# A change to a kernel

A Trainium2 kernel in raw Bass. Each change is traced through the code before it is run; then its result is given, and at the end why.

## The inputs

From the reference program:

~~~python
D_MODEL = 1024
BATCH = 1
SEQ = 512
DEPTH = 2
N_MIXERS = 3
ROPE_THETA = 500000.0
NORM_EPS = 1e-6
BLOCK = 128
NEG_INF = -1e30
SWA_HEADS = 16
SWA_KV_HEADS = 4
SWA_HEAD_DIM = D_MODEL // SWA_HEADS
SWA_GROUP = SWA_HEADS // SWA_KV_HEADS
SWA_WINDOW = 128
SWA_ROT = SWA_HEAD_DIM // 4
RWKV_HEAD_DIM = 64
RWKV_HEADS = D_MODEL // RWKV_HEAD_DIM
RWKV_DECAY_LORA = 64
RWKV_A_LORA = 64
RWKV_GATE_LORA = 160
RWKV_GN_EPS = 64e-5
MLA_HEADS = 16
MLA_NOPE = 64
MLA_ROPE = 32
MLA_V = 64
MLA_Q_LORA = 384
MLA_KV_LORA = 256
FFN_DIM = 2816
CONV_WIDTH = 3
F32 = jnp.float32
DEPTH_2 = 1
N_MEM = 256
A_HEADS = 4
A_HEAD_DIM = 64
A_V_DIM = 2 * A_HEAD_DIM
B_GROUPS = ((128, 1), (512, 4), (2048, 16))
B_HEADS_PER_GROUP = 4
B_HEAD_DIM = 128
C_HEADS = 4
C_HEAD_DIM = 128
N_BRANCHES = 3
BRANCH_WIDTH = 512
D_FF = -(-8 * D_MODEL // (3 * 256)) * 256
Q_BLOCK = 128
EPS = 1e-6
ALIBI_MAX_BIAS = 8.0
A_QK_COLS = A_HEADS * 2 * A_HEAD_DIM
A_V_COLS = A_HEADS * A_V_DIM
D_IN = sum(IN_SIZES)
def setup_inputs(seed=0):
    out = dict(first_inputs(seed))
    for name, value in second_inputs(seed + 1).items():
        if name != "x":
            out[name + "_2"] = value
    return out
def setup_inputs(seed=0):
    import zlib
    import numpy as np
    out = dict(_drawn_inputs(seed))
    spreads = {}
    factors = {'swa_q_gain': 6.419,
     'swa_k_gain': 5.587,
     'swa_sinks': 8.0,
     'rwkv_w1': 4.434,
     'rwkv_w2': 4.402,
     'rwkv_lnx_b': 7.229,
     'norm_mix_2': 4.928,
     'b_gate_2': 8.0,
     'a_q_norm_2': 8.0,
     'a_k_norm_2': 8.0,
     'a_lambda_q2_2': 44.368,
     'a_lambda_k2_2': 200.0,
     'a_subln_2': 29.43,
     'b_q_norm_2': 8.0,
     'b_k_norm_2': 8.0,
     'mem_norm_2': 8.0,
     'c_q_norm_2': 8.0,
     'c_k_norm_2': 8.0,
     'norm_ffn_2': 5.373}
    for name, (base, spread) in spreads.items():
        noise = np.random.default_rng([zlib.crc32(name.encode()), seed]).standard_normal(out[name].shape)
        drawn = base * np.exp(spread * noise) if base else spread * noise
        out[name] = __import__('jax').numpy.asarray(drawn.astype(out[name].dtype))
    for name, factor in factors.items():
        out[name] = (out[name] * factor).astype(out[name].dtype)
    return out
~~~

## The kernel

This version passes the check below. Parts that the changes do not touch are left out, as marked.

~~~python
import math
from contextlib import ExitStack
import numpy as np
import concourse.bass as bass
from concourse import mybir
F32 = mybir.dt.float32
F32R = mybir.dt.float32r
ALU = mybir.AluOpType
ACT = mybir.ActivationFunctionType
AX = mybir.AxisListType
P = 128
T = 512
D = 1024
KT = D // P
TT = T // P
# ... lines 16 to 19 left out
PIECE = 8 * P
RING = 5
SPLITS = 3
# ... lines 23 to 39 left out
def tile_table():
    s = [("swa_q", KT)] * 8 + [("swa_k", KT)] * 4 + [("swa_v", KT)] * 2 + [("swa_o", KT)] * KT
    s += [("up0", KT)] * (2 * FT) + [("down0", FT)] * KT
    s += [("rw_v", KT)] * 8 + [("rw_w1", KT)] + [("rw_r", KT)] * 8 + [("rw_a1", KT)] + [("rw_k", KT)] * 8 + \
        [("rw_g1", KT)] * 2 + [("rw_o", KT)] * KT
    s += [("up1", KT)] * (2 * FT) + [("down1", FT)] * KT
    s += [("a_q", KT)] * 4 + [("a_k", KT)] * 4 + [("a_v", KT)] * 4 + [("mix0", KT), ("mix0", 4)] * KT
    for h in range(4):
        s += [(f"b_q{h}", KT)] * 3 + [(f"b_k{h}", KT)] * 3 + [(f"b_v{h}", KT)] * 3
    s += [("mix1", KT), ("mix1", 4)] * KT
    s += [("c_k", KT)] * 4 + [("c_v", KT)] * 4 + [("c_q", KT)] * 4 + [("mix2", KT), ("mix2", 4)] * KT
    s += [("out", KT)] * KT
    s += [("up2", KT)] * (2 * FT) + [("down2", FT)] * KT
    return s
# ... lines 54 to 78 left out
    before, upto = [], []
# ... lines 80 to 83 left out
    after = [np.where(half_ == q, i > t, i < t) for q in range(2)]
# ... lines 85 to 98 left out
CONST_SETS = [["ident", "ones", "blk", "half"], ["perm", "cos", "sin", "band"],
              ["lane_mask", "diag", "diag_t", "merge", "eye64", "reset"], ["dist", "dist0", "dist1", "dist2"]]
CONST_W = {"ident": P, "ones": P, "blk": P, "half": 2, "perm": P, "cos": T, "sin": T, "band": 3 * P,
           "lane_mask": 6 * 64, "diag": P, "diag_t": P, "merge": 2 * P, "eye64": 64, "reset": T,
           "dist": 896, "dist0": 896, "dist1": 896, "dist2": 896}
CONST_SIZE = [sum(CONST_W[n] for n in s) for s in CONST_SETS]
# ... lines 105 to 108 left out
        self.sem, self.names, self.n = sem, list(names), 0
        self.index = {n: i for i, n in enumerate(self.names)}
    def inc(self, ins, name):
        assert self.names[self.n % len(self.names)] == name, (name, self.names[self.n % len(self.names)])
        ins.then_inc(self.sem, 1)
        self.n += 1
    def wait(self, eng, j, name):
        eng.wait_ge(self.sem, j * len(self.names) + self.index[name] + 1)
# ... lines 117 to 119 left out
def build(nc, ctx, x_in, mem_in, w_in, vec_in, row_in, const_in, small_in, x_spill, out):
    sems = {}
    def sem(name):
        if name not in sems:
            sems[name] = ctx.enter_context(nc.semaphore(name))
        return sems[name]
# ... lines 126 to 134 left out
    def at(off, *dims):
        n = int(np.prod(dims))
        assert off + n <= TOTAL, off + n
        v = arena[:, off:off + n]
        if len(dims) == 1:
            return v
        if len(dims) == 2:
            return v.rearrange("p (a b) -> p a b", a=dims[0])
        return v.rearrange("p (a b c) -> p a b c", a=dims[0], b=dims[1])
    n_pairs = [0]
    def pair(off, tiles, cols):
        out_ = []
        assert off + 2 * tiles * cols <= TOTAL, off
        for i in range(tiles):
            n_pairs[0] += 1
            out_.append([nc.alloc_sbuf_tensor_at(f"{part}{n_pairs[0]}", [P, cols], F32R,
                                                 offset=start + 4 * (off + (2 * i + j) * cols))[:, :]
                         for j, part in enumerate(("high", "low"))])
        return out_
    XAT = take(KT * T)
    xT = at(XAT, KT, T)
    ring = [at(take(PIECE), PIECE) for _ in range(RING)]
    wsplit = pair(take(2 * SPLITS * PIECE), SPLITS, PIECE)
# ... lines 158 to 161 left out
    BASE = top[0]
# ... lines 163 to 165 left out
    def const(which, name):
        off = 0
# ... lines 168 to 177 left out
    def vcol(name, i=0):
        return vec[:, VEC[name] + i:VEC[name] + i + 1]
    banks = ctx.enter_context(nc.psum_tensor("banks", [P, 8 * 512], F32))
    psum = [banks[:, 512 * i:512 * i + 512] for i in range(8)]
# ... lines 182 to 190 left out
    sinkm = tiny[:, 88:92]
# ... lines 192 to 199 stand in the diff
        for _, n in cut(kts):
            pieces_of[-1].append(len(pieces))
            pieces.append((off, n * P))
            off += n * P * P
    release = {}
    piece_done = sem("piece_done")
    ring_full = [sem(f"ring_full{i}") for i in range(RING)]
    w_high = sem("weights_high")
    w_low = sem("weights_low")
    copied = sem("copied")
    phase_end = sem("phase_end")
    def bank_of(t):
        return psum[t % LIN_BANKS]
    def wait_bank(pe, t):
        if t - LIN_BANKS in release:
            s, v = release[t - LIN_BANKS]
            pe.wait_ge(s, v)
    def wait_tile(eng, t):
        eng.wait_ge(piece_done, pieces_of[t][-1] + 1)
    def split_high(act, w):
# ... lines 220 to 225 left out
        act.activation(wsplit[w % SPLITS][0][:, 0:n], ring[w % RING][:, 0:n], ACT.Copy).then_inc(w_high, 1)
    def split_low(pool, w):
        if w >= len(pieces):
            return
        pool.wait_ge(w_high, w + 1)
# ... lines 231 to 237 stand in the diff
    units = {}
    def unit_list():
        out_ = []
        def add(ph, **k):
# ... lines 242 to 245 left out
        for h in range(4):
            for qb in range(TT):
                for g in range(3):
                    r = (1, 2, 4)[g]
                    lo, hi = max(0, qb - r), min(TT - 1, qb + r)
# ... lines 251 to 279 left out
    F = Mem()
    o = BASE + 2 * KT * T
    F.hid = pair(o, FT, T); o += 2 * FT * T
    F.sg = at(o, 2, 512); o += 1024
    F.stmp = at(o, 2, 512); o += 1024
    assert o <= NORM, o
    F.acc = at(NORM, 4, 512)
# ... lines 287 to 325 left out
    for name, h0 in hn.items():
        for i, t in enumerate(tiles_of.get(name, [])):
            release[t] = (HN_Q, h0 + i + 1)
# ... lines 329 to 335 stand in the diff
            nv += len(tiles_of[name])
        for t in tiles_of[name]:
            nco += 1
            release[t] = (copied, nco)
    v_turned, v_moved = sem("values_turned"), sem("values_moved")
# ... lines 341 to 355 left out
        release[t] = (hid_ready, 2 * FT + n // 2 + 1) if n % 2 else (glu_gate, n // 2 + 1)
# ... lines 357 to 369 left out
    kp_full = sem("kp_full")
    TURN0 = {"a_o": 0, "b_o": 4, "c_o": 8}
    OUT_BANK = {"a_o": 5, "b_o": 2, "c_o": 2}
    x_saved, x_back = sem("x_saved"), sem("x_back")
# ... lines 374 to 384 left out
    PAIRS = [(i, qb, max(0, qb - 1), min(TT - 1, qb + 1) - max(0, qb - 1) + 1) for i in range(8) for qb in range(TT)]
    DIFFS = [(h, qb) for h in range(4) for qb in range(TT)]
    two_of = lambda v, s: v[:, 2 * s:2 * s + 2]
    bias_ready = sem("bias_ready")
# ... lines 389 to 395 stand in the diff
    for name, n, source, v0 in [("tok0", 8, N_H, 0), ("swa_o", 8, None, 0), ("ch0", 8, N_H, 8), ("hid0", FT, hid_ready, 0),
                                ("xv", 48, xv_ready, 0), ("z", 8, z_ready, 0), ("ch1", 8, N_H, 24),
# ... lines 398 to 400 left out
        SG[name] = (ns, source, v0)
        ns += n
    def act_split(act, name, i, src, dst):
        s0, source, v0 = SG[name]
        if source is not None:
            act.wait_ge(source, v0 + i + 1)
        act.activation(dst[0], src((s0 + i) % 2), ACT.Copy).then_inc(act_high, 1)
    def dve_split(dve, name, i, src, dst):
        s0 = SG[name][0]
        dve.wait_ge(act_high, s0 + i + 1)
        dve.tensor_tensor(dst[1], src((s0 + i) % 2), dst[0].bitcast(F32), ALU.subtract).then_inc(act_low, 1)
    def dve_free(dve, name, i):
        if SG[name][0] + i >= 2:
            dve.wait_ge(act_low, SG[name][0] + i - 1)
    def wait_split(pe, name, i):
        pe.wait_ge(act_low, SG[name][0] + i + 1)
    def linker(eng, s):
        n = [0]
        def link(ins):
            n[0] += 1
            ins.then_inc(s, 1)
            eng.wait_ge(s, n[0])
        return link
    o = BASE
    R = Mem()
    R.k = at(XAT, KT, T)
    R.h = at(o, KT, T); R.xx = at(o + KT * T, KT, T)
    o += 2 * KT * T
    R.r = at(o, KT, T); o += KT * T
    R.v = at(o, TT, D); o += TT * D
    R.w1h = at(o, T); o += T
    R.a1h = at(o, T); o += T
    R.g1h = at(o, 2, T); o += 2 * T
    R.xv = [pair(o, KT, T), pair(o + 2 * KT * T, KT, T)]
    o += 4 * KT * T
    R.stmp = at(o, 2, T); o += 2 * T
    R.vt = at(o, T); o += T
    assert o <= TOTAL, o
    o = BASE
    R.w2 = [at(o + 2 * P * i, 2, P) for i in range(2)]
    o += 4 * P
    kp_rw = at(o, CONST_SIZE[2]); o += CONST_SIZE[2]
# ... lines 443 to 446 left out
    CORE = o
    R.AR, R.BK = [], []
# ... lines 449 to 451 left out
    R.Y = [[at(o + 1024 * i + 512 * d, TT, 2, C) for d in range(2)] for i in range(2)]; o += 2048
    R.AM = [at(o + 768 * i, 2, 2, 3 * C) for i in range(2)]; o += 2 * 768
    R.TK = [at(o + 768 * i, 2, 384) for i in range(2)]; o += 2 * 768
    R.U = [at(o + 256 * i, 2, 2, C) for i in range(2)]; o += 512
    R.D = at(o, 2, 2, C); o += 256
    R.NM = at(o, 2, 3, P); o += 768
    R.P2 = at(o, 2, 2, P); o += 512
    R.P4 = at(o, 2, 2, P); o += 512
    R.X = at(o, 2, C); o += P
    R.SA = at(o, 2, C); o += P
    R.S = at(o, 2, C); o += P
    R.sum = at(o, 2, C); o += P
    R.bp, R.zt = at(o, T), at(o + T, T); o += 2 * T
    R.F = [at(o + 16 * i, 2 * NC) for i in range(2)]; o += 32
# ... lines 466 to 488 stand in the diff
    INV_ACT = two("S1", "S2", "S3", "T", "Q1", "Q2")
    INV_DVE = two("DT", "D", "M", "U2", "U3", "U4", "U5", "U6")
    INV_POOL = two("U1")
    SEQ_PE, SEQ_ACT, SEQ_DVE = ["R", "SA", "S", "Y"], ["SA", "Y"], ["X", "S"]
# ... lines 493 to 499 stand in the diff
    ITERS = KT * TT
    PI, PJ, PX, PP = psum[0:2], psum[2:4], psum[4:6], psum[6:8]
    both_x, both_p = (banks[:, 1024 * k:1024 * k + 1024].rearrange("p (h b) -> p h b", h=2) for k in (2, 3))
    hf = lambda i: slice(64 * i, 64 * i + 64)
    def lane(c, q, p):
        d = p ^ q
# ... lines 506 to 524 stand in the diff
        def lora(j, n, bank):
            d = int(n[2])
            src, i = (R.w1h, 0) if n[:2] == "sw" else (R.a1h, 1)
            pe.wait_ge(w2_full[j % 2], 16 * (j // 2 + 1))
            rp.inc(pe.matmul(bank, R.w2[j % 2][hf(d), i, :], src[hf(d), :], start=True, stop=True), n)
        def bonus(j, bank):
            bd.wait(pe, j, "rkk")
# ... lines 532 to 537 stand in the diff
                src = R.bp[:, t * P:(t + 1) * P] if n == "bt" else R.Y[j % 2][0][:, t, :, :].rearrange("p a b -> p (a b)")
                mm = pe.transpose(bank[:, t * P:(t + 1) * P], src, ident)
            op.inc(mm, n)
        def aux(i, q):
            j, slot = i // TT, 2 * (i % TT) + q
            bank = PP[1]
            if slot == 0 and j + 1 < KT:
                ss(j + 1, bank)
            elif 1 <= slot <= 4 and j + 1 < KT:
                lora(j + 1, PRE_PE[slot], bank)
            elif slot == 5:
# ... lines 549 to 554 stand in the diff
                rd.wait(pe, j + 1, "mx")
            elif 1 <= slot <= 4 and j + 1 < KT:
# ... lines 557 to 566 stand in the diff
            if c == 0:
                rd.wait(pe, j, "AR1")
                rg.wait(pe, j, "BK1")
            if i:
                a2.wait(pe, i - 1, "Q2_1")
# ... lines 572 to 667 left out
        def advance_state(it, q):
# ... lines 669 to 679 left out
            for h in range(2):
# ... lines 681 to 683 left out
                if last and h == 0:
# ... lines 685 to 693 stand in the diff
                scores(i)
# ... lines 695 to 717 left out
            if off:
                aux(i, 1)
                for h in range(2):
# ... lines 721 to 726 stand in the diff
                for h in range(2):
                    merge(i, h, 2)
                for h in range(2):
                    grow(i, h, 6)
# ... lines 731 to 746 stand in the diff
                "rw_g1": lambda k: (R.g1h[:, 0, :], P) if k == 0 else (R.g1h[0:32, 1, :], 32)}
        funcs = {"rw_w1": ACT.Tanh, "rw_g1": ACT.Sigmoid}
        def high(i, kt):
            if i >= 2:
                wait_tile(act, tiles_of[VARIANTS[i - 2][0]][-1])
# ... lines 752 to 773 stand in the diff
            link(act.activation(rn, rn, ACT.Ln, bias=ZB, scale=2.0 ** 40))
            ra.inc(act.activation(rn, rn, ACT.Exp, bias=LNB, scale=-0.5), "rn")
        def sigmoid(j, n, bank):
            d = int(n[2])
            dst, bias = (sw, "w0") if n[:2] == "sw" else (sa, "a0")
            rp.wait(act, j, n)
            if j:
                rg.wait(act, j - 1, "BK1")
            ra.inc(act.activation(dst[d], bank, ACT.Sigmoid, bias=vcol(bias, 8 * d + j)), n)
            if n == "sa1":
                act.preload_act_table_set("natural_log_exp_and_others")
        def factor(j, n):
# ... lines 786 to 799 left out
        def rstd(j):
            od.wait(act, j, "var")
            link(act.activation(R.v8, R.v8, ACT.Ln, bias=GNEPS, scale=1.0 / 64))
            oa.inc(act.activation(R.v8, R.v8, ACT.Exp, bias=ZB, scale=-0.5), "rstd")
# ... lines 804 to 818 stand in the diff
            more = j + 1 < KT
            def ev(name, h, dst, n):
                p2.wait(act, i, f"{name}_{h}")
                a2.inc(act.activation(dst, PJ[h][:, 0:n], ACT.Copy), f"{name}_{h}")
            def solved(q):
                pc.wait(act, 2 * (i - 1) + q, "SA")
# ... lines 825 to 861 left out
# ... lines 862 to 867 stand in the diff
                    factor(j + 1, "ei1")
# ... lines 869 to 877 left out
            if off:
                if c == 2 and more:
                    factor(j + 1, "ei0")
                for h in range(2):
# ... lines 882 to 895 stand in the diff
        for kt in range(1, KT, 2):
# ... lines 897 to 899 left out
# ... lines 900 to 917 stand in the diff
            ra.wait(pool, j, f"sa{d}")
            rd.wait(pool, j, "kkn")
            if j:
                bd.wait(pool, j - 1, "rkk")
# ... lines 922 to 924 left out
        def b_k(j, d):
            ra.wait(pool, j, f"ei{d}")
            rg.wait(pool, j, f"kd{d}")
            pool.tensor_tensor(R.BK[j % 2][d][0], sa[d], ei[d], ALU.mult)
            rg.inc(pool.tensor_tensor(R.BK[j % 2][d][1], kdd[d], ei[d], ALU.mult), f"BK{d}")
# ... lines 930 to 939 stand in the diff
            if c == 0 and j + 2 < KT:
                rp.wait(pool, j, "sa1")
                load_w2(j + 2)
            for h in range(2):
                d2.wait(pool, i, f"D_{h}")
                g2.inc(pool.tensor_tensor(R.U[i % 2][:, h, :, :], R.D[:, h, :, :],
# ... lines 946 to 951 stand in the diff
                k_a(j + 1, 1)
            if c == 3 and more:
# ... lines 954 to 961 stand in the diff
# ... lines 962 to 966 left out
        def low(n_):
            dve_split(dve, "xv", n_, lambda p: R.stmp[:, p, :], R.xv[n_ // KT % 2][n_ % KT])
        for i, (name, mu) in enumerate(VARIANTS):
            for kt in range(KT):
# ... lines 971 to 976 left out
                dve.scalar_tensor_tensor(R.stmp[:, (SG["xv"][0] + n_) % 2, :], R.xx[:, kt, :], vcol("mu", 8 * mu + kt), h[:, kt, :],
# ... lines 978 to 990 stand in the diff
        below = kp_rw[:, below:below + 3 * P].rearrange("p (m b) -> p m b", m=3)
# ... lines 992 to 994 left out
        def floor_k(j, bank):
            rp.wait(dve, j, "ss")
            rd.inc(dve.tensor_scalar(rn, bank, 1e-24, None, ALU.max), "mx")
# ... lines 998 to 1020 left out
        def a_(j, d):
            ra.wait(dve, j, f"ea{d}")
# ... lines 1023 to 1025 left out
        def rkk(j):
            rg.wait(dve, j, "kds")
            bd.inc(dve.scalar_tensor_tensor(bprod, R.r[:, j, :], vcol("r_k", j), kdd[0], ALU.mult, ALU.mult), "rkk")
# ... lines 1029 to 1034 stand in the diff
            v4 = R.v[:, :, j * P:(j + 1) * P].rearrange("p t (h d) -> p t h d", h=2)
            b4 = R.bon[j % 2].rearrange("p (t h) -> p t h", t=TT).unsqueeze(3).to_broadcast([P, TT, 2, 64])
            bd.wait(dve, j, "bon")
            od.inc(dve.tensor_tensor(R.bp.rearrange("p (t h d) -> p t h d", t=TT, h=2), v4, b4, ALU.mult), "bp")
        def y_mean(j):
            ac.wait(dve, 2 * (TT * j + TT - 1) + 1, "Y")
            od.inc(dve.tensor_tensor(y8(j, 0), y8(j, 0), y8(j, 1), ALU.add), "ysum")
# ... lines 1042 to 1050 left out
            od.inc(dve.tensor_reduce(R.v8, y8(j, 1), AX.X, ALU.add), "var")
        def y_normed(j):
            oa.wait(dve, j, "rstd")
            od.inc(dve.tensor_tensor(y8(j, 0), y8(j, 0), bc(R.v8), ALU.mult), "yn")
# ... lines 1055 to 1073 stand in the diff
            at_ = (c, slot)
# ... lines 1075 to 1100 left out
            elif at_ == (2, "U4"):
                if more:
                    chunk_sums(j + 1, 1)
# ... lines 1104 to 1112 stand in the diff
                a_(j + 1, 0)
# ... lines 1114 to 1119 left out
            elif at_ == (3, "U5") and prev:
# ... lines 1121 to 1126 stand in the diff
            more = j + 1 < KT
            def add_u(s):
                for h in range(2):
                    p2.wait(dve, i, f"U{s}_{h}")
# ... lines 1131 to 1146 left out
                dc.inc(dve.tensor_tensor(R.S, R.sum, f, ALU.mult), "S")
# ... lines 1148 to 1170 left out
                spread(i, "U4")
# ... lines 1172 to 1177 stand in the diff
            if seq:
# ... lines 1179 to 1183 left out
        y_average(KT - 1)
# ... lines 1185 to 1201 stand in the diff
        for q in range(4):
            sp.dma_start(xT[:, 2 * q:2 * q + 2, :], x_in[:, 2 * q * T:(2 * q + 2) * T].rearrange("p (k t) -> p k t", k=2)) \
              .then_inc(x_loaded[q], 16)
        for n, (off_, w) in enumerate(pieces):
            if n >= RING:
                sp.wait_ge(w_low, n - RING + 1)
# ... lines 1208 to 1215 left out
    def _(pe):
        def tile(t, rhs, gate=None, mid=None):
            wait_bank(pe, t)
            for p, (b0, n) in zip(pieces_of[t], cut(kts_of[t])):
                pe.wait_ge(w_low, p + 1)
                hi, lo = wsplit[p % SPLITS]
                for b in range(n):
# ... lines 1223 to 1231 left out
                    if b == n - 1:
                        mm.then_inc(piece_done, 1)
                    if mid and kt == kts_of[t] // 2:
                        mid()
# ... lines 1236 to 1241 stand in the diff
            if H >= 2:
# ... lines 1243 to 1251 left out
        def turn_values(name, f, src):
            v0, c0 = VT[name]
            v = v0 + f
            pe.wait_ge(copied, c0 + f + 1)
            if v >= 2:
                pe.wait_ge(v_moved, v - 1)
            if f < 2 and name in ("b_v1", "b_v2", "b_v3"):
                pe.wait_ge(AT_D, units["b" + str(int(name[-1]) - 1)][-1]["G"] + 1)
            for q in range(src.shape[-1] // P):
                mm = pe.transpose(psum[6 + v % 2][:, q * P:(q + 1) * P], src[:, q * P:(q + 1) * P], ident)
            mm.then_inc(v_turned, 1)
        def project(names, rhs, gate=None):
            seq = [(name, f, t, N_MEM if name in ("c_k", "c_v") else T) for name in names
                   for f, t in enumerate(tiles_of[name])]
            def small(i):
                if 1 <= i <= len(seq):
                    name, f, _, width = seq[i - 1]
# ... lines 1269 to 1283 left out
        def attend(ph):
            us = units[ph]
            L = LAG[ph]
# ... lines 1287 to 1405 left out
        def turn_out(name, src, n, after=None):
# ... lines 1407 to 1426 left out
        project(["swa_q", "swa_k", "swa_v"], lambda name: h_split, gate=lambda kt: wait_split(pe, "tok0", kt))
        attend_swa()
        fm("swa_o", h_split, gate=lambda kt: wait_split(pe, "swa_o", kt))
        norm("ch0")
        ffn(0)
# ... lines 1432 to 1438 stand in the diff
        project(["a_q", "a_k", "a_v"], lambda name: h_split, gate=lambda kt: wait_split(pe, "mix", kt))
# ... lines 1440 to 1459 left out
        project(["c_k", "c_v", "c_q"], lambda name: h_split if name == "c_q" else (lambda kt: B.memn[kt]),
                gate=lambda kt: wait_split(pe, "mem", kt))
# ... lines 1462 to 1469 left out
    def _(act):
        link = linker(act, act_chain)
        def advance(t):
            for p in pieces_of[t]:
                split_high(act, p + SPLITS)
# ... lines 1475 to 1496 left out
        def copy_tiles(name, dst, func=ACT.Copy, only=None, buffers=2):
            for k, t in enumerate(tiles_of[name]):
                if only is not None and k != only:
                    continue
                wait_tile(act, t)
                if name in VT:
                    v = VT[name][0] + k
                    if v >= buffers:
                        act.wait_ge(v_turned, v - buffers + 1)
                d, m = dst(k)
                act.activation(d, bank_of(t)[0:m, 0:d.shape[-1]], func).then_inc(copied, 1)
                advance(t)
# ... lines 1509 to 1536 left out
        def attend(ph):
            us = units[ph]
            L = LAG[ph]
# ... lines 1540 to 1661 left out
        copy_tiles("swa_v", lambda k: (M.pts[:, (VT["swa_v"][0] + k) % 2, :], P))
# ... lines 1663 to 1670 left out
        stream_tiles("rw_o", "ch1")
# ... lines 1672 to 1735 left out
    def _(pool):
        link = linker(pool, pool_chain)
        def add_square(name, j, width=T):
# ... lines 1739 to 1746 left out
                pool.tensor_copy(a, s).then_inc(N_ACC, 1)
# ... lines 1748 to 1758 stand in the diff
                    add_square(norm_name, j - 1)
# ... lines 1760 to 1769 left out
        advance("up0")
# ... lines 1771 to 1779 stand in the diff
        dist0 = sum(CONST_SIZE[:3])
        pool.wait_ge(act_low, SG["mix"][0] + KT)
        pool.dma_start(B.dist, const_in[:, dist0:dist0 + 896]).then_inc(kp_full, 16)
        pool.wait_ge(kp_full, 16 * (N_KP + 1))
# ... lines 1784 to 1811 left out
    def _(dve):
        link = linker(dve, dve_chain)
# ... lines 1814 to 1856 left out
        def move_values(name, dst, only=None):
            for f in range(len(tiles_of[name])):
                if only is not None and f != only:
                    continue
                v = VT[name][0] + f
                dve.wait_ge(v_turned, v + 1)
                d = dst(f)
                dve.tensor_copy(d, psum[6 + v % 2][:, 0:d.shape[1] * P].rearrange("p (a b) -> p a b", b=P)).then_inc(v_moved, 1)
# ... lines 1865 to 1871 left out
        def attend(ph):
            us = units[ph]
            L = LAG[ph]
# ... lines 1875 to 1984 left out
            def low(i):
                dve_split(dve, f"hid{L}", i, lambda p: F.stmp[:, p, :], F.hid[i])
# ... lines 1987 to 2057 left out
            def low(f):
                dve_split(dve, "mixed", f, lambda p: B.stmp[:, p, :], B.mixed[f])
# ... lines 2060 to 2103 left out
    def fm(w, tiles):
        s.extend(_fm(w, tiles))
# ... lines 2106 to 2108 left out
        fm(down, [t(i) for i in range(KT)])
# ... lines 2110 to 2113 left out
    fm(w, [t(i) for i in range(8)])
    fm(w, [np.concatenate([np.arange(1024 + 64 * h, 1088 + 64 * h)] * 2) for h in range(4)])
    fm(w, [t(i, 1280) for i in range(2)])
    fm(a["swa_w_o"][0], [t(i) for i in range(KT)])
    conv_ffn(0)
    both = lambda n: np.concatenate([a[n][0][0], a[n][0][1]], axis=1)
# ... lines 2120 to 2133 left out
    fm(w, [t(i) for i in range(12)])
# ... lines 2135 to 2140 left out
    fm(w, [t(i, 6144) for i in range(4)])
# ... lines 2142 to 2181 left out
    spill = nc.dram_tensor("x_spill", (P, KT * T), F32, kind="Internal").ap()
# ... lines 2183 to 2186 left out
~~~

## The check

Each version is built for the chip and then run in the instruction-level simulator with its race detector on. The run must end, and the outputs must be finite and agree with the reference within bounds. A version can fail by a data race, a semaphore race, a deadlock, NaN or inf, wrong values, a read of memory that it has not written, or a refusal by the build. The simulator fills memory that was never written with NaN and refuses most reads of bytes that still belong to an earlier tile.

## Change 1, to the kernel above

~~~diff
--- before.py
+++ after.py
@@ -192,8 +192,15 @@
     first_inv = tiny[:, 92:101]
     tiles_of, kts_of, pieces_of = {}, [], []
     pieces = []
+    stored = {}
     off = 0
     for name, kts in tile_table():
+        stored.setdefault(name, []).append(off)
+        off += kts * P * P
+    swapped = {"rw_r": "rw_k", "rw_k": "rw_r"}
+    for name, kts in tile_table():
+        name = swapped.get(name, name)
+        off = stored[name].pop(0)
         tiles_of.setdefault(name, []).append(len(kts_of))
         kts_of.append(kts)
         pieces_of.append([])
@@ -231,7 +238,7 @@
         n = pieces[w][1]
         hi, lo = wsplit[w % SPLITS]
         pool.tensor_tensor(lo[:, 0:n], ring[w % RING][:, 0:n], hi[:, 0:n].bitcast(F32), ALU.subtract).then_inc(w_low, 1)
-    BARRIERS = ["rwkv", "core", "gate"]
+    BARRIERS = ["rwkv"]
     def barrier(eng, phase):
         eng.drain().then_inc(phase_end, 1)
         eng.wait_ge(phase_end, 4 * (BARRIERS.index(phase) + 1))
@@ -329,7 +336,7 @@
     nco = 0
     VT = {}
     nv = 0
-    for name in ["swa_v", "rw_v", "rw_w1", "rw_r", "rw_a1", "rw_k", "rw_g1", "a_v"] + \
+    for name in ["swa_v", "rw_v", "rw_w1", "rw_k", "rw_a1", "rw_r", "rw_g1", "a_v"] + \
             [f"b_v{h}" for h in range(4)] + ["c_v"]:
         if "_v" in name:
             VT[name] = (nv, nco)
@@ -389,7 +396,7 @@
     turned = sem("out_turned")
     turned_out = sem("out_copied")
     dve_chain, act_chain, pool_chain = sem("dve_chain"), sem("act_chain"), sem("pool_chain")
-    xv_ready, z_ready = sem("xv_ready"), sem("z_ready")
+    xv_ready, z_ready = sem("xv_ready"), sem("core_gate_dve")
     act_high, act_low = sem("acts_high"), sem("acts_low")
     SG = {}
     ns = 0
@@ -466,23 +473,26 @@
     R.E, R.cc, R.dd = at(o, 2, NC), at(o + 16, 2, NC), at(o + 32, 2, NC); o += 48
     R.bon = [at(o + 8 * i, 8) for i in range(2)]; o += 16
     R.m8, R.v8 = at(o, 8), at(o + 8, 8); o += 16
+    g2_slot = at(o, 2, P); o += 2 * P
     assert o <= TOTAL, o
-    R.g2 = at(CORE, 2, D)
-    R.z = pair(CORE + 2 * D, KT, T)
-    R.ztmp = at(CORE + 2 * D + 2 * KT * T, 2, T)
+    TMP = BASE + 4 * P + CONST_SIZE[2]
+    R.g2 = [g2_slot] * (KT - 1) + [at(TMP + 512 * 11, 2, P)]
+    R.z = pair(CORE, 4, T) + pair(TMP, 2, T) + pair(TMP + 6 * 512, 2, T)
     sw, sa, kdd = tmp[0:2], tmp[2:4], tmp[4:6]
     rn, kkn = tmp[6], tmp[7]
     er, bprod = tmp[8:10], tmp[10]
     G = [tmp[11], rn]
     ea, ei = [sw[0], rn], [tmp[11], sw[1]]
-    VARIANTS = [("rw_v", 3), ("rw_w1", 1), ("rw_r", 0), ("rw_a1", 4), ("rw_k", 2), ("rw_g1", 5)]
-    N_KP = 2
+    VARIANTS = [("rw_v", 3), ("rw_w1", 1), ("rw_k", 2), ("rw_a1", 4), ("rw_r", 0), ("rw_g1", 5)]
+    XV = KT * len(VARIANTS)
+    N_KP = 1
     PRE_PE = ["ss", "sw0", "sa0", "sw1", "sa1"]
     PRE_ACT = ["ksq", "rn", "sw0", "sa0", "sw1", "sa1", "er0", "ea0", "ei0", "er1", "ea1", "ei1", "F"]
     PRE_DVE = ["mx", "kkn", "G0", "G1", "AR0", "AR1"]
     PRE_POOL = ["kd0", "kd1", "BK0", "BK1", "kds"]
     BON_PE, BON_DVE = ["sum"], ["rkk", "bon"]
-    POST_PE, POST_ACT, POST_DVE = ["bt", "yt"], ["rstd", "zt"], ["bp", "ysum", "var", "yn", "z"]
+    GATE_PE, GATE_DVE = ["gate"], ["z"]
+    POST_PE, POST_ACT, POST_DVE = ["bt", "yt"], ["rstd", "zt"], ["bp", "ysum", "var", "yn", "y"]
     two = lambda *s: [f"{n}_{h}" for n in s for h in range(2)]
     INV_PE = ["NT", "A"] + two("S1") + ["S2_0", "U2_0", "S2_1", "U2_1", "S3_0", "U3_0", "S3_1", "U3_1"] + \
         two("T", "U4", "Q1", "U5", "Q2", "U6")
@@ -493,7 +503,7 @@
     def steps():
         return [Steps(sem("core_" + n), l) for n, l in
                 (("pre_pe", PRE_PE), ("pre_act", PRE_ACT), ("pre_dve", PRE_DVE), ("pre_pool", PRE_POOL),
-                 ("bonus_pe", BON_PE), ("bonus_dve", BON_DVE),
+                 ("bonus_pe", BON_PE), ("bonus_dve", BON_DVE), ("gate_pe", GATE_PE), ("gate_dve", GATE_DVE),
                  ("post_pe", POST_PE), ("post_act", POST_ACT), ("post_dve", POST_DVE),
                  ("inv_pe", INV_PE), ("inv_act", INV_ACT), ("inv_dve", INV_DVE), ("inv_pool", INV_POOL),
                  ("seq_pe", SEQ_PE), ("seq_act", SEQ_ACT), ("seq_dve", SEQ_DVE))]
@@ -506,19 +516,10 @@
         ch = c if d == 0 else TT - 1 - c
         return d, ch, 2 * ch + p
     w2_full = [sem(f"w2_full{i}") for i in range(2)]
+    g2_full = sem("g2_full")
     xx_ready = sem("xx_ready")
     def pe_rwkv(pe, tile, turn_values):
-        for i, (name, _) in enumerate(VARIANTS):
-            for k, t in enumerate(tiles_of[name]):
-                def turn_last():
-                    if name == "rw_v" and k:
-                        turn_values("rw_v", k - 1, R.vt)
-                    elif i == 1:
-                        turn_values("rw_v", KT - 1, R.vt)
-                tile(t, lambda kt: R.xv[i % 2][kt], (lambda kt: wait_split(pe, "xv", KT * i + kt)) if k == 0 else None,
-                     turn_last)
-        barrier(pe, "core")
-        rp, ra, rd, rg, bp, bd, op, oa, od, p2, a2, d2, g2, pc, ac, dc = steps()
+        rp, ra, rd, rg, bp, bd, tp, td, op, oa, od, p2, a2, d2, g2, pc, ac, dc = steps()
         def ss(j, bank):
             ra.wait(pe, j, "ksq")
             rp.inc(pe.matmul(bank, blk, rn, start=True, stop=True), "ss")
@@ -532,6 +533,10 @@
             for t in range(TT):
                 mm = pe.matmul(bank[:, 2 * t:2 * t + 2], bprod[:, t * P:(t + 1) * P], half, start=True, stop=True)
             bp.inc(mm, "sum")
+        def gate(j, bank):
+            pe.wait_ge(g2_full, 16 * (j + 1))
+            pe.matmul(bank, R.g2[j][:, 0, :], R.g1h[:, 0, :], start=True, stop=False)
+            tp.inc(pe.matmul(bank, R.g2[j][0:32, 1, :], R.g1h[0:32, 1, :], start=False, stop=True), "gate")
         def turn_y(j, n, bank):
             od.wait(pe, j, "bp" if n == "bt" else "yn")
             for t in range(TT):
@@ -549,6 +554,11 @@
                 bonus(j, bank)
             elif slot >= 6 and j:
                 turn_y(j - 1, POST_PE[slot - 6], bank)
+        def aux_gate(i):
+            j = i // TT
+            if i % TT == 2 and j >= 2:
+                bd.wait(pe, j, "bon")
+                gate(j - 2, PP[1])
         def aux_left(i, q):
             j, slot = i // TT, 2 * (i % TT) + q
             if slot == 0 and j + 1 < KT:
@@ -557,10 +567,12 @@
                 ra.wait(pe, j + 1, PRE_PE[slot])
             elif slot == 5:
                 bd.wait(pe, j, "bon")
+                if j >= 2:
+                    td.wait(pe, j - 2, "z")
             elif slot == 6 and j:
                 oa.wait(pe, j - 1, "zt")
             elif slot == 7 and j:
-                od.wait(pe, j - 1, "z")
+                od.wait(pe, j - 1, "y")
         def scores(i):
             j, c = i // TT, i % TT
             AR, BK = R.AR[j % 2], R.BK[j % 2]
@@ -685,9 +697,26 @@
                     pc.inc(mm, "S")
             pc.inc(mm, "Y")
         eye = kview(kp_rw, 2, "eye64")
-        ss(0, psum[0])
-        for b, n in enumerate(PRE_PE[1:]):
-            lora(0, n, psum[1 + b])
+        def between_products(i, name, k):
+            if name == "rw_v" and k:
+                turn_values("rw_v", k - 1, R.vt)
+            elif i == 1:
+                turn_values("rw_v", KT - 1, R.vt)
+            elif name == "rw_r" and k == 2:
+                ss(0, psum[2])
+            elif name == "rw_r" and k == 3:
+                pe.wait_ge(v_moved, VT["rw_v"][0] + KT)
+                pe.wait_ge(*release[tiles_of["rw_a1"][0]])
+                for b, n in enumerate(PRE_PE[1:]):
+                    lora(0, n, psum[3 + b])
+        for i, (name, _) in enumerate(VARIANTS):
+            for k, t in enumerate(tiles_of[name]):
+                tile(t, lambda kt: R.xv[i % 2][kt], (lambda kt: wait_split(pe, "xv", KT * i + kt)) if k == 0 else None,
+                     lambda: between_products(i, name, k))
+        for t in tiles_of["rw_g1"]:
+            pe.wait_ge(*release[t])
+        ra.wait(pe, 0, "sa1")
+        pe.wait_ge(kp_full, 16 * N_KP)
         for i in range(ITERS + 1):
             off, seq = i < ITERS, i > 0
             if off:
@@ -721,6 +750,7 @@
                     merge(i, h, 1)
                 for h in range(2):
                     grow(i, h, 5)
+                aux_gate(i)
             if seq:
                 solve(i - 1, 1)
             if off:
@@ -731,16 +761,10 @@
                 aux_left(i, 1)
             if seq:
                 advance_state(i - 1, 1)
-        turn_y(KT - 1, "bt", psum[2])
-        turn_y(KT - 1, "yt", psum[3])
-        barrier(pe, "gate")
-        pe.wait_ge(kp_full, 16 * N_KP)
-        for j in range(KT):
-            if j >= 2:
-                pe.wait_ge(z_ready, j - 1)
-            pe.matmul(psum[2 + j % 2][:, :], R.g2[:, 0, j * P:(j + 1) * P], R.g1h[:, 0, :], start=True, stop=False)
-            pe.matmul(psum[2 + j % 2][:, :], R.g2[0:32, 1, j * P:(j + 1) * P], R.g1h[0:32, 1, :], start=False, stop=True) \
-              .then_inc(sem("g_done"), 1)
+        gate(KT - 2, psum[2])
+        gate(KT - 1, psum[3])
+        turn_y(KT - 1, "bt", psum[7])
+        turn_y(KT - 1, "yt", psum[6])
     def act_rwkv(act, link, copy_tiles):
         dsts = {"rw_v": lambda k: (R.vt, P), "rw_r": lambda k: (R.r[:, k, :], P), "rw_k": lambda k: (R.k[:, k, :], P),
                 "rw_w1": lambda k: (R.w1h, P), "rw_a1": lambda k: (R.a1h, P),
@@ -752,22 +776,13 @@
             act_split(act, "xv", KT * i + kt, lambda p: R.stmp[:, p, :], R.xv[i % 2][kt])
         for kt in range(KT):
             high(0, kt)
-        for i, (name, _) in enumerate(VARIANTS):
-            n = len(tiles_of[name])
-            if i == 1:
-                act.wait_ge(x_saved, 16)
-            for k in range(n):
-                if n == 8 and i + 1 < len(VARIANTS):
-                    high(i + 1, k)
-                copy_tiles(name, dsts[name], funcs.get(name, ACT.Copy), only=k, buffers=1)
-            if n < 8 and i + 1 < len(VARIANTS):
-                for kt in range(KT):
-                    high(i + 1, kt)
-        barrier(act, "core")
-        rp, ra, rd, rg, bp, bd, op, oa, od, p2, a2, d2, g2, pc, ac, dc = steps()
+        rp, ra, rd, rg, bp, bd, tp, td, op, oa, od, p2, a2, d2, g2, pc, ac, dc = steps()
         def ksq(j):
             if j:
                 rd.wait(act, j - 1, "AR1")
+            else:
+                act.wait_ge(xv_ready, XV)
+                act.wait_ge(*release[tiles_of["rw_k"][-1]])
             ra.inc(act.activation(rn, R.k[:, j, :], ACT.Square, scale=vcol("k_k", j)), "ksq")
         def norm_k(j):
             rd.wait(act, j, "mx")
@@ -804,15 +819,51 @@
         def shifted_bonus(j, bank):
             op.wait(act, j, "bt")
             if j:
-                od.wait(act, j - 1, "z")
+                od.wait(act, j - 1, "y")
             oa.inc(act.activation(R.zt, bank, ACT.Identity, bias=vcol("lnx_b", j)), "zt")
-        ksq(0)
-        act.preload_act_table_set("natural_log_exp_and_others")
-        norm_k(0)
-        for b, n in enumerate(PRE_PE[1:]):
-            sigmoid(0, n, psum[1 + b])
-        for n in PRE_ACT[6:]:
-            factor(0, n)
+        def z_high(j):
+            act_split(act, "z", j, lambda p: R.r[:, j, :], R.z[j])
+        def copy(name, k):
+            copy_tiles(name, dsts[name], funcs.get(name, ACT.Copy), only=k, buffers=1)
+        for i, (name, _) in enumerate(VARIANTS):
+            if i == 1:
+                act.wait_ge(x_saved, 16)
+            if name in ("rw_v", "rw_k"):
+                for k in range(KT):
+                    high(i + 1, k)
+                    copy(name, k)
+            elif name in ("rw_w1", "rw_a1"):
+                for kt in range(5):
+                    high(i + 1, kt)
+                copy(name, 0)
+                for kt in range(5, KT):
+                    high(i + 1, kt)
+            elif name == "rw_r":
+                for kt in range(4):
+                    high(i + 1, kt)
+                copy(name, 0)
+                for kt in range(4, KT):
+                    high(i + 1, kt)
+                copy(name, 1)
+                ksq(0)
+                act.preload_act_table_set("natural_log_exp_and_others")
+                norm_k(0)
+                copy(name, 2)
+                copy(name, 3)
+                for b, n in enumerate(PRE_PE[1:]):
+                    sigmoid(0, n, psum[3 + b])
+                copy(name, 4)
+                copy(name, 5)
+                for n in ("er0", "ea0", "ei0"):
+                    factor(0, n)
+                copy(name, 6)
+                for n in ("er1", "ea1", "ei1", "F"):
+                    factor(0, n)
+                copy(name, 7)
+            else:
+                copy(name, 0)
+                copy(name, 1)
+                act.preload_act_table_set("natural_log_exp_and_others")
         for i in range(ITERS + 1):
             off, seq = i < ITERS, i > 0
             j, c = i // TT, i % TT
@@ -862,6 +913,11 @@
             if off:
                 for h in range(2):
                     ev("T", h, R.TK[i % 2][:, h, :], 384)
+                if j == KT - 1 and c:
+                    if c == 1:
+                        rd.wait(act, j, "AR1")
+                        rg.wait(act, j, "BK1")
+                    z_high(2 * c - 2)
                 if c == 2 and more:
                     factor(j + 1, "ea0")
                 if c == 3 and more:
@@ -882,14 +938,15 @@
                     ev("Q2", h, flat(R.P2[:, h, :, :]), 256)
                 if c == 2 and j:
                     rstd(j - 1)
+                if j == KT - 1 and c:
+                    z_high(2 * c - 1)
             if seq:
                 outputs(1)
         rstd(KT - 1)
-        shifted_bonus(KT - 1, psum[2])
-        barrier(act, "gate")
-        for j in range(KT):
-            act_split(act, "z", j, lambda p: R.ztmp[:, p, :], R.z[j])
-    def pool_rwkv(pool, advance):
+        shifted_bonus(KT - 1, psum[7])
+        z_high(KT - 2)
+        z_high(KT - 1)
+    def pool_rwkv(pool, advance, advance_tiles, load_back):
         n = NORMS.index("tok1")
         h, xx = R.h, R.xx
         plx = linker(pool, sem("pool_xx"))
@@ -900,18 +957,13 @@
             plx(pool.tensor_copy(xx[:, kt, T - 1:T], h[:, kt, T - 2:T - 1]))
             plx(pool.tensor_scalar(xx[:, kt, :], xx[:, kt, :], 0.5, None, ALU.mult))
             pool.tensor_tensor(xx[:, kt, :], xx[:, kt, :], h[:, kt, :], ALU.subtract).then_inc(xx_ready, 1)
-        for name, _ in VARIANTS:
-            advance(name)
-        pool.wait_ge(act_low, SG["z"][0])
+        rp, ra, rd, rg, bp, bd, tp, td, op, oa, od, p2, a2, d2, g2, pc, ac, dc = steps()
         def load_w2(j):
             pool.dma_start(R.w2[j % 2], small_in[:, 0:2 * D].rearrange("p (a b) -> p a b", a=2)[:, :, j * P:(j + 1) * P]) \
                 .then_inc(w2_full[j % 2], 16)
-        load_w2(0)
-        load_w2(1)
-        pool.dma_start(kp_rw, const_in[:, sum(CONST_SIZE[:2]):sum(CONST_SIZE[:3])]).then_inc(kp_full, 16)
-        pool.wait_ge(kp_full, 16)
-        barrier(pool, "core")
-        rp, ra, rd, rg, bp, bd, op, oa, od, p2, a2, d2, g2, pc, ac, dc = steps()
+        def load_g2(j):
+            pool.dma_start(R.g2[j], small_in[:, 2 * D:4 * D].rearrange("p (a b) -> p a b", a=2)[:, :, j * P:(j + 1) * P]) \
+                .then_inc(g2_full, 16)
         eye = kview(kp_rw, 2, "eye64")
         pl = linker(pool, sem("pool_core"))
         def k_a(j, d):
@@ -930,10 +982,26 @@
         def k_sum(j):
             rg.wait(pool, j, "BK1")
             rg.inc(pool.tensor_tensor(kdd[0], kdd[0], kdd[1], ALU.add), "kds")
+        for name, _ in VARIANTS[:4]:
+            advance(name)
+        r_tiles = tiles_of["rw_r"]
+        advance_tiles(r_tiles[0:1])
+        pool.wait_ge(xv_ready, XV)
+        load_w2(0)
+        load_w2(1)
+        pool.dma_start(kp_rw, const_in[:, sum(CONST_SIZE[:2]):sum(CONST_SIZE[:3])]).then_inc(kp_full, 16)
+        advance_tiles(r_tiles[1:4])
         k_a(0, 0)
+        advance_tiles(r_tiles[4:5])
         k_a(0, 1)
+        advance_tiles(r_tiles[5:7])
+        wait_tile(pool, r_tiles[-1])
         b_k(0, 0)
         b_k(0, 1)
+        advance_tiles(r_tiles[7:8])
+        advance("rw_g1")
+        load_g2(0)
+        pool.wait_ge(kp_full, 16 * N_KP)
         for i in range(ITERS):
             j, c = i // TT, i % TT
             more = j + 1 < KT
@@ -946,6 +1014,16 @@
                                           eye.unsqueeze(1).to_broadcast([P, 2, C]), ALU.add), f"U1_{h}")
             if c == 0:
                 k_sum(j)
+            if c == 0 and j == KT - 1:
+                rd.wait(pool, j, "AR1")
+                load_back()
+            if c == 3 and j >= 2:
+                tp.wait(pool, j - 2, "gate")
+                load_g2(j - 1)
+                if j == KT - 1:
+                    rg.wait(pool, j, "BK1")
+                    pool.wait_ge(g2_full, 16 * j)
+                    load_g2(j)
             if c == 1 and more:
                 k_a(j + 1, 0)
             if c == 2 and more:
@@ -954,8 +1032,6 @@
                 b_k(j + 1, 0)
             if c == 3 and more:
                 b_k(j + 1, 1)
-        barrier(pool, "gate")
-        pool.dma_start(R.g2, small_in[:, 2 * D:4 * D].rearrange("p (a b) -> p a b", a=2)).then_inc(kp_full, 16)
     def dve_rwkv(dve, link, move_values):
         h = R.h
         n = NORMS.index("tok1")
@@ -978,13 +1054,10 @@
                                          ALU.mult, ALU.add).then_inc(xv_ready, 1)
                 if n_:
                     low(n_ - 1)
-                if i == 1 and kt:
-                    move_values("rw_v", lambda f: R.v[:, :, f * P:(f + 1) * P], only=kt - 1)
-            if i == 1:
-                move_values("rw_v", lambda f: R.v[:, :, f * P:(f + 1) * P], only=KT - 1)
-        low(KT * len(VARIANTS) - 1)
-        barrier(dve, "core")
-        rp, ra, rd, rg, bp, bd, op, oa, od, p2, a2, d2, g2, pc, ac, dc = steps()
+                if i == 1 and kt or i == 2 and kt == 4:
+                    move_values("rw_v", lambda f: R.v[:, :, f * P:(f + 1) * P], only=kt - 1 if i == 1 else KT - 1)
+        low(XV - 1)
+        rp, ra, rd, rg, bp, bd, tp, td, op, oa, od, p2, a2, d2, g2, pc, ac, dc = steps()
         lanes = kview(kp_rw, 2, "lane_mask").rearrange("p (q b) -> p q b", q=2)
         diag = kview(kp_rw, 2, "diag").rearrange("p (q b) -> p q b", q=2)
         below = const(2, "diag_t")[0]
@@ -1029,6 +1102,12 @@
         def keep_bonus(j):
             bp.wait(dve, j, "sum")
             bd.inc(dve.tensor_copy(R.bon[j % 2], PP[1][:, 0:8]), "bon")
+        def z_gate(j, bank):
+            od.wait(dve, j, "y")
+            tp.wait(dve, j, "gate")
+            td.inc(dve.tensor_tensor(R.r[:, j, :], bank, R.r[:, j, :], ALU.mult), "z")
+        def z_low(j):
+            dve_split(dve, "z", j, lambda p: R.r[:, j, :], R.z[j])
         y8 = lambda j, d: R.Y[j % 2][d].rearrange("p a b c -> p (a b) c")
         bc = lambda v: v.unsqueeze(2).to_broadcast([P, 8, 64])
         def y_bonus(j):
@@ -1055,19 +1134,24 @@
         def y_out(j, bank):
             op.wait(dve, j, "yt")
             oa.wait(dve, j, "zt")
-            od.inc(dve.scalar_tensor_tensor(R.r[:, j, :], bank, vcol("lnx_w", j), R.zt, ALU.mult, ALU.add), "z")
-        link(dve.memset(R.S, 0.0))
+            od.inc(dve.scalar_tensor_tensor(R.r[:, j, :], bank, vcol("lnx_w", j), R.zt, ALU.mult, ALU.add), "y")
         link(dve.memset(R.E, 0.0))
-        floor_k(0, psum[0])
+        floor_k(0, psum[2])
         kk(0)
+        dve.wait_ge(kp_full, 16 * N_KP)
         for d in range(2):
             decay_sums(0, d)
             chunk_sums(0, d)
             centre(0, d)
             exclusive(0, d)
+        wait_tile(dve, tiles_of["rw_r"][-1])
+        dve.wait_ge(*release[tiles_of["rw_r"][0]])
         for d in range(2):
             a_(0, d)
             r_(0, d)
+        wait_tile(dve, tiles_of["rw_g1"][-1])
+        dve.wait_ge(*release[tiles_of["rw_g1"][-1]])
+        link(dve.memset(R.S, 0.0))
         def spread(i, slot):
             j, c = i // TT, i % TT
             more, prev = j + 1 < KT, j > 0
@@ -1104,9 +1188,10 @@
                 if prev:
                     y_var(j - 1)
             elif at_ == (2, "U5"):
-                keep_bonus(j)
                 if more:
                     centre(j + 1, 1)
+                if j >= 2:
+                    z_gate(j - 2, PP[1])
             elif at_ == (2, "U6") and more:
                 exclusive(j + 1, 1)
             elif at_ == (3, "M") and more:
@@ -1121,6 +1206,8 @@
                 y_out(j - 1, PP[1])
             elif at_ == (3, "U6") and more:
                 r_(j + 1, 1)
+            if j == KT - 1 and c and slot in ("U2", "U5"):
+                z_low(2 * c - 2 if slot == "U5" else 2 * c - 3) if slot == "U5" or c > 1 else None
         for i in range(ITERS + 1):
             off, seq = i < ITERS, i > 0
             j, c = i // TT, i % TT
@@ -1172,6 +1259,8 @@
             if seq:
                 add_values(1)
             if off:
+                if c == 2:
+                    keep_bonus(j)
                 add_u(5)
                 spread(i, "U5")
                 add_u(6)
@@ -1185,17 +1274,13 @@
         y_centre(KT - 1)
         y_square(KT - 1)
         y_var(KT - 1)
+        z_low(KT - 3)
+        z_gate(KT - 2, psum[2])
         y_normed(KT - 1)
-        y_out(KT - 1, psum[3])
-        barrier(dve, "gate")
-        for j in range(KT + 1):
-            if j < KT:
-                dve.wait_ge(sem("g_done"), j + 1)
-                dve_free(dve, "z", j)
-                dve.tensor_tensor(R.ztmp[:, (SG["z"][0] + j) % 2, :], psum[2 + j % 2][:, :], R.r[:, j, :], ALU.mult) \
-                   .then_inc(z_ready, 1)
-            if j:
-                dve_split(dve, "z", j - 1, lambda p: R.ztmp[:, p, :], R.z[j - 1])
+        z_low(KT - 2)
+        y_out(KT - 1, psum[6])
+        z_gate(KT - 1, psum[3])
+        z_low(KT - 1)
     block = ctx.enter_context(nc.Block())
     @block.sync
     def _(sp):
@@ -1236,6 +1321,22 @@
         def fm(name, rhs, gate=None):
             for k, t in enumerate(tiles_of[name]):
                 tile(t, rhs, gate if k == 0 else None)
+        def two_tiles(t, rhs, gate):
+            halves = [(u, pieces_of[u][0]) for u in (t, t + 1)]
+            for u, p in halves:
+                wait_bank(pe, u)
+                pe.wait_ge(w_low, p + 1)
+            for kt in range(KT):
+                gate(kt)
+                x = rhs(kt)
+                c = slice(kt * P, (kt + 1) * P)
+                for u, p in halves:
+                    hi, lo = wsplit[p % SPLITS]
+                    pe.matmul(bank_of(u), hi[:, c], x[0], start=kt == 0, stop=False)
+                    pe.matmul(bank_of(u), hi[:, c], x[1], start=False, stop=False)
+                    mm = pe.matmul(bank_of(u), lo[:, c], x[0], start=False, stop=kt == KT - 1)
+                    if kt == KT - 1:
+                        mm.then_inc(piece_done, 1)
         def head_sum(H, group, width, ph):
             s = att(ph)
             pe.wait_ge(HN_SQ, H + 1)
@@ -1432,7 +1533,10 @@
         norm("tok1")
         barrier(pe, "rwkv")
         pe_rwkv(pe, tile, turn_values)
-        fm("rw_o", lambda kt: R.z[kt], gate=lambda kt: wait_split(pe, "z", kt))
+        z_split = lambda kt: R.z[kt]
+        two_tiles(tiles_of["rw_o"][0], z_split, lambda kt: wait_split(pe, "z", kt))
+        for t in tiles_of["rw_o"][2:]:
+            tile(t, z_split)
         norm("ch1")
         ffn(1)
         norm("mix")
@@ -1748,11 +1852,13 @@
             else:
                 pool.wait_ge(N_ACC, i)
                 pool.tensor_tensor(a, a, s, ALU.add).then_inc(N_ACC, 1)
+        def advance_tiles(tiles):
+            for t in tiles:
+                for p in pieces_of[t]:
+                    split_low(pool, p + SPLITS)
         def advance(*names):
             for name in names:
-                for t in tiles_of[name]:
-                    for p in pieces_of[t]:
-                        split_low(pool, p + SPLITS)
+                advance_tiles(tiles_of[name])
         def stream_tiles(name, norm_name):
             for j, t in enumerate(tiles_of[name]):
                 if j and norm_name:
@@ -1771,9 +1877,10 @@
         stream_tiles("down0", "tok1")
         pool.dma_start(x_spill, xT.rearrange("p k t -> p (k t)")).then_inc(x_saved, 16)
         barrier(pool, "rwkv")
-        pool_rwkv(pool, advance)
-        pool.wait_ge(x_saved, 16)
-        pool.dma_start(xT.rearrange("p k t -> p (k t)"), x_spill).then_inc(x_back, 16)
+        def load_back():
+            pool.wait_ge(x_saved, 16)
+            pool.dma_start(xT.rearrange("p k t -> p (k t)"), x_spill).then_inc(x_back, 16)
+        pool_rwkv(pool, advance, advance_tiles, load_back)
         stream_tiles("rw_o", "ch1")
         advance("up1")
         stream_tiles("down1", "mix")
~~~

### Trace

1. Hunks in order.
- Tile table: `stored` and `swapped` run rw_k before rw_r at unchanged weight offsets.
- `BARRIERS` loses "core" and "gate".
- The `copied` order follows the new tile order. `z_ready` becomes `sem("core_gate_dve")`.
- Layout: `g2_slot` is added, and `R.z` moves onto CORE and TMP. VARIANTS is reordered, `N_KP = 1`, and GATE steps are added.
- PE: `gate`, `aux_gate`, and prologue products inside the rw_r tiles (banks 2 to 6). The tail uses banks 2, 3, 7, 6. `two_tiles` handles rw_o.
- ACT: prologue interleaved with the copies; `z_high` inside the last j.
- Pool: loads moved, `load_g2` and `load_back` in the loop, `advance_tiles`.
- DVE: prologue waits, `keep_bonus` moved, `z_gate`, `z_low`.

2. Do the swapped tiles fetch the right weights? Both names have 8 tiles of KT, so `stored[name].pop(0)` gives each its own offsets. The list at `nco` reads v, w1, k, a1, r, g1, the same as VARIANTS and ACT's copies. A KT tile is one piece (8*P). Closed.

3. Without the "core" barrier, which early buffers does the core overlay? The first stage has h and xx at BASE..+8192, followed by r, v, w1h, a1h, g1h, then xv (16384 words), stmp 1024, vt 512. In the core, w2 takes 512, the constants 384+128+128+256+64+512 = 1472, and twelve tmp of 512 take 6144. The sum is 8128, so these fit under h and xx. The lines that set CORE are left out; this count fits CORE standing at xv.

4. Writes into h and xx. Their last readers are DVE's `scalar_tensor_tensor` trips, each incrementing `xv_ready`. ACT's `ksq(0)` waits `xv_ready` at XV = 48, Pool waits 48 before `load_w2(0)`, and DVE's first write there, `floor_k(0)`, waits for "ss", which follows `ksq(0)`. Ordered.

5. Writes into xv. rw_r is i=4 and reads xv[0]; rw_g1 is i=5 and reads xv[1]. AR and BK (8192 words if sized as in step 3) fall on xv[0]; DVE and Pool both wait `wait_tile(..., tiles_of["rw_r"][-1])` before writing them. From CORE, Y ends at 10240, AM 11776, TK 13312, U 13824, D 14080, NM 14848, P2 15360, P4 15872, and S stands at 16128 to 16256, inside xv[1]. `link(dve.memset(R.S, 0.0))` now follows the wait on the last rw_g1 tile, and PE starts the core after the g1 releases. bp and zt fall on stmp. F is at 17408, E at 17440, and g2_slot at 17520 to 17776, all inside vt (17408 to 17920). DVE moved value 7 at i=2, kt=4, after `v_turned`, so vt was read before `xv_ready` 48. E's memset and `load_g2(0)` are both behind that. The end stays below vt's end, so space holds.

6. Does the first stage hang? ACT at i=1 issues high(2,0..4), copies w1, then high(2,5..7). DVE's stt(2,4) comes before move 7. Move 7 needs turn 7 in the middle of tile w1, whose copy of v7 is already issued. stt(2,5) follows. No cycle.

7. The rw_r stage. PE tile r2 issues `ss(0, psum[2])`. `ksq(0)` comes after copy r1 and all of high(5,·), so `xv_ready` reaches 48. `norm_k` precedes copy r2; r3 needs at most an earlier copy. The loras sit in r3, after `v_moved` clears bank 6 and rw_a1 is copied. Pool lows: after r0 they reach r3. r[1:4] gives r4, r5, r6, whose highs come at copies 1, 2, 3. `k_a(0,0)` waits sa0, after copy 3. r4 then gives low r7 (high at copy 4); r5 and r6 give g1's two pieces. PE r7 therefore runs, and DVE's and Pool's waits on it end. The factors between copies 5 and 7 need G from DVE, which comes before DVE waits for r7. No cycle. LIN_BANKS is left out; its value decides banks 2 to 5, and no printed line contradicts two linear banks.

8. Gate in the loop. At c=2 bank 7 gets bonus (slot 5); DVE copies it in `keep_bonus`; PE's `aux_gate` waits "bon", then writes. `z_gate(j-2)` reads at (2,"U5"), and `aux_left` slot 5 waits `td` "z" before slot 6 rewrites the bank. Bank 7 is ordered.

Could the wait on "bon" block PE while DVE needs PE? DVE reaches `keep_bonus` after `add_values(1)`; PE waits ahead of `solve(i - 1, 1)`. If "R" for q=1 were produced inside `solve`, this would be a cycle. The bodies are left out. `SEQ_PE` names R apart from SA, and DVE places the addition between U4 and U5, which fits an earlier product. This remains the largest open point.

9. g2 slots. gate(0) at j=2 waits 16. Pool at c=3 waits `tp` "gate" j-2, then loads j-1. At j=7 it loads 6, waits `g2_full` 112 = 7·16, and loads 7 into tmp[11] after BK1. tmp[11] is G[0]/ei[0], whose last reader is BK0. Thresholds stay unambiguous.

10. `load_back` overwrites R.k in xT at j=7, c=0, after AR1 of j=7. ksq, kk and k_a for j=7 precede it, k_a through Pool's own wait for kd in `b_k`. x_saved is waited. Later kp_full wait: 16*(N_KP+1) = 32 matches one earlier load. Closed.

11. R.z. z[0..3] lie on CORE..+4096. If AR and BK are laid out buffer by buffer, that is buffer 0, last read for it=27 at i=28. ACT writes z[0] at i=29 after `ev("T")`, whose PE product follows those reads in order. z[4], z[5] on sw, sa and z[6], z[7] on rn, kkn, er come after AR1 and BK1 of j=7. kdd and bprod are untouched.

Low order: c=1 U5:0; c=2 U2:1, U5:2; c=3 U2:3, U5:4; tail 5, 6, 7. High order: 0,1 / 2,3 / 4,5 / 6,7. The counts match, given that `spread` is called at "U2", in left-out lines. z(5) is made at j=7, c=2, before its high at c=3. `z_ready` counts the same single "z" increments, so i+1 is right.

12. Tail. PE issues gate 6 (bank 2), gate 7 (bank 3), bt (7), yt (6). PJ was read by ACT for Q2, on which U6 depends. The loop's last turned output in bank 7 has been read by the wait for "y" at slot 7. DVE: z_gate(6), yn, z_low(6). ACT: rstd, zt after bt, z_high(6). bt needs only "bp" and the gates. yt needs yn, which does not need z. No cycle. Each DVE instruction has one PSUM input, and matmul outputs stay in PSUM.

13. `two_tiles`. o0 and o1 need splits ahead: the lows of r7, g1_0 and g1_1 give o0, o1, o2, three distinct slots. Piece increments come o0 then o1. Banks 0 and 1 were drained before "yn", which PE awaited. Neither tile needs the other's release. The later rw_o tiles follow on PE after z 7.

14. Weighing. No printed line shows a fault. The riskiest new access is the rewrite of shared bank 7 by `gate`, closed by `bd.wait(pe, j, "bon")` and `td.wait(pe, j - 2, "z")`. The remaining risk is a hang through the unseen place of the "R" product, or a bank race if LIN_BANKS exceeded two. The forecast is that the version should pass.

Verdict before the run: it passes the check (chance of passing: 77 in 100).

### Result

The version passed the check. It also gave the right result on a Trainium2 chip.

## Why change 1 passed

A near version failed with a data race:

~~~text
PsumBankConflict: PSUM bank conflict (core 0): DVE READ(banks) and the earlier PE WRITE(banks) both use PSUM bank 0, partitions 0-31, and nothing orders them: the earlier instruction is PE instruction #3737 and engine DVE is only synchronized with PE instructions through #3721.
Prior Instruction I-5375 :  PE Matmult out=[dt.float32@banks_set+262:[[4096, 128], [1, 2]]] in=[dt.float32@arena_49_set+16592:[[53168, 128], [1, 2]], dt.float32@arena_49_set+24288:[[53168, 128], [1, 128]]] start_tensor_calc=True stop_tensor_calc=True tile_size=(128, 128) tile_position=(0, 0)  update:S[core_bonus_pe]++1
[cut]
~~~

From that version to this one (the hunks that bear on the fault; one other is left out):

~~~diff
--- before.py
+++ after.py
@@ -479,5 +479,4 @@
     R.g2 = [g2_slot] * (KT - 1) + [at(TMP + 512 * 11, 2, P)]
     R.z = pair(CORE, 4, T) + pair(TMP, 2, T) + pair(TMP + 6 * 512, 2, T)
-    PE_BONUS = slice(256, 264)
     sw, sa, kdd = tmp[0:2], tmp[2:4], tmp[4:6]
     rn, kkn = tmp[6], tmp[7]
@@ -530,7 +529,6 @@
             pe.wait_ge(w2_full[j % 2], 16 * (j // 2 + 1))
             rp.inc(pe.matmul(bank, R.w2[j % 2][hf(d), i, :], src[hf(d), :], start=True, stop=True), n)
-        def bonus(j):
+        def bonus(j, bank):
             bd.wait(pe, j, "rkk")
-            bank = PI[0][:, PE_BONUS]
             for t in range(TT):
                 mm = pe.matmul(bank[:, 2 * t:2 * t + 2], bprod[:, t * P:(t + 1) * P], half, start=True, stop=True)
@@ -554,9 +552,12 @@
                 lora(j + 1, PRE_PE[slot], bank)
             elif slot == 5:
-                bonus(j)
-                if j >= 2:
-                    gate(j - 2, bank)
+                bonus(j, bank)
             elif slot >= 6 and j:
                 turn_y(j - 1, POST_PE[slot - 6], bank)
+        def aux_gate(i):
+            j = i // TT
+            if i % TT == 2 and j >= 2:
+                bd.wait(pe, j, "bon")
+                gate(j - 2, PP[1])
         def aux_left(i, q):
             j, slot = i // TT, 2 * (i % TT) + q
@@ -565,6 +566,8 @@
             elif 1 <= slot <= 4 and j + 1 < KT:
                 ra.wait(pe, j + 1, PRE_PE[slot])
-            elif slot == 5 and j >= 2:
-                td.wait(pe, j - 2, "z")
+            elif slot == 5:
+                bd.wait(pe, j, "bon")
+                if j >= 2:
+                    td.wait(pe, j - 2, "z")
             elif slot == 6 and j:
                 oa.wait(pe, j - 1, "zt")
@@ -748,4 +751,5 @@
                 for h in range(2):
                     grow(i, h, 5)
+                aux_gate(i)
             if seq:
                 solve(i - 1, 1)
@@ -1098,11 +1102,9 @@
         def keep_bonus(j):
             bp.wait(dve, j, "sum")
-            bd.inc(dve.tensor_copy(R.bon[j % 2], PI[0][:, PE_BONUS]), "bon")
+            bd.inc(dve.tensor_copy(R.bon[j % 2], PP[1][:, 0:8]), "bon")
         def z_gate(j, bank):
             od.wait(dve, j, "y")
             tp.wait(dve, j, "gate")
-            z_ = dve.tensor_tensor(R.r[:, j, :], bank, R.r[:, j, :], ALU.mult)
-            z_.then_inc(z_ready, 1)
-            td.n += 1
+            td.inc(dve.tensor_tensor(R.r[:, j, :], bank, R.r[:, j, :], ALU.mult), "z")
         def z_low(j):
             dve_split(dve, "z", j, lambda p: R.r[:, j, :], R.z[j])
@@ -1187,5 +1189,4 @@
                     y_var(j - 1)
             elif at_ == (2, "U5"):
-                keep_bonus(j)
                 if more:
                     centre(j + 1, 1)
@@ -1259,4 +1260,6 @@
                 add_values(1)
             if off:
+                if c == 2:
+                    keep_bonus(j)
                 add_u(5)
                 spread(i, "U5")
~~~

The delicate place is PSUM bank 7, `PP[1]`. Besides the state products of `advance_state`, it carries the next pair's products, the bonus, the new gate product and the two turned outputs in turn. The bonus goes there through `bonus(j, bank)`. `keep_bonus` waits "sum", copies `PP[1][:, 0:8]` and increments "bon". `aux_gate` holds the gate matmul behind `bd.wait(pe, j, "bon")`. `td.wait(pe, j - 2, "z")` then holds slot 6 until `z_gate` has read the bank.

The near version kept the bonus out of bank 7, which the gate product still used, by writing it to `PI[0][:, PE_BONUS]`, that is bank 0, columns 256 to 263. The write in the message is the last of its four matmuls: `banks` offset 262 = 256 + 2·3, with `update:S[core_bonus_pe]++1`. DVE was ordered with PE only through #3721, and this write is #3737. `keep_bonus` waits for that very increment, so the clashing read is likely another DVE read of `PI[0]`, of the inverse's own products; the message does not name its instruction.

The message applies its rule by bank and partitions, and the PSUM page of the Trainium skill says the same: disjoint columns of one bank and quadrant still collide. Returning the bonus to bank 7 removes that write from bank 0, and the waits on "bon" and "z" keep bank 7 in order.

The trace in hindsight. The forecast was right. Step 8 decided it: it named the bank 7 hand-over and the two waits that close it. Step 5 cites step 3 for the size of AR and BK, which step 3 does not count. Recounted: 8128 words, S at 16128 to 16256, 7·16 = 112, and the high and low orders of z.

Steps 3, 5 and 11 rested on left-out lines for CORE and for the layout of AR and BK, step 7 on LIN_BANKS, and step 8 on the unseen place of the "R" product and the left-out body of `add_values`, whose call is printed. Step 8's reading of the `SEQ_PE` names was a guess. The pass settles for the simulator that no hang follows from waiting on "bon" ahead of `solve(i - 1, 1)`, and that no bank race comes from LIN_BANKS.

To carry over. When a small product is moved into a PSUM bank to avoid sharing another, list every engine's reads of the new bank, since unused columns give no protection. When one bank serves several products in turn, check that each next matmul waits for the previous reader.
